# A change to a kernel

A Trainium2 kernel in Tile. Each change is traced through the code before it is run; then its result is given, and at the end why.

## The inputs

From the reference program:

~~~python
D_MODEL = 1024
BATCH = 1
SEQ = 256
DEPTH = 2
CTX_LEN = 256
GRID_W = 64
EPS = 1e-6
ROPE_BASE = 10000.0
Q_BLOCK = 128
MLA_HEADS = 8
MLA_Q_RANK = 384
MLA_KV_RANK = 256
MLA_NOPE = 64
MLA_ROPE = 32
MLA_V = 64
MLA_SCALE = (MLA_NOPE + MLA_ROPE) ** -0.5
GLA_HEADS = 4
GLA_DK = 64
GLA_DV = 128
GLA_GATE_RANK = 16
GLA_GATE_TAU = 16.0
GLA_CHUNK = 64
GLA_QK_W = GLA_HEADS * GLA_DK
GLA_V_W = GLA_HEADS * GLA_DV
NA_HEADS = 8
NA_HEAD_DIM = 64
NA_KH = 8
NA_KW = 16
NA_W = NA_HEADS * NA_HEAD_DIM
NA_SCALE = NA_HEAD_DIM ** -0.5
FFN_HIDDEN = ((8 * D_MODEL + 3 * 256 - 1) // (3 * 256)) * 256
N_BRANCH = 3
MLA_OUT_W = MLA_HEADS * MLA_V
A_SPLITS = (MLA_Q_RANK, MLA_KV_RANK, MLA_ROPE)
B_SPLITS = (GLA_QK_W, GLA_QK_W, GLA_V_W, GLA_V_W, GLA_GATE_RANK, GLA_GATE_RANK)
C_SPLITS = (NA_W, NA_W, NA_W)
GROUP_SPLITS = (sum(A_SPLITS), sum(B_SPLITS), sum(C_SPLITS), N_BRANCH * D_MODEL)
IN_WIDTH = sum(GROUP_SPLITS)
kernel_name = "hybrid_mla_gla_natten_adaln_trunk"
~~~

The reference program's inputs, by name, type and shape:

~~~text
x: float32 [1, 256, 1024]
c: float32 [1, 1024]
ctx: float32 [1, 256, 1024]
c_ctx: float32 [1024]
w_mod: float32 [2, 1024, 6144]
b_mod: float32 [2, 6144]
norm1_w: float32 [2, 1024]
w_in: float32 [2, 1024, 6848]
mla_q_norm_w: float32 [2, 384]
mla_kv_norm_w: float32 [2, 256]
mla_w_q_up: float32 [2, 384, 768]
mla_w_kv_up: float32 [2, 256, 1024]
gla_w_gate_f: float32 [2, 16, 256]
gla_b_gate_f: float32 [2, 256]
gla_w_gate_b: float32 [2, 16, 256]
gla_b_gate_b: float32 [2, 256]
gla_norm_w: float32 [2, 128]
na_rpb: float32 [2, 8, 15, 31]
w_a_o: float32 [2, 512, 1024]
w_b_o: float32 [2, 512, 1024]
w_c_o: float32 [2, 512, 1024]
w_out: float32 [2, 1024, 1024]
norm2_w: float32 [2, 1024]
w_ffn_in: float32 [2, 1024, 5632]
w_ffn_out: float32 [2, 2816, 1024]
final_norm_w: float32 [1024]
~~~

## The kernel

This version passes the check below. Parts that the changes do not touch are left out, as marked.

~~~python
from contextlib import ExitStack
import numpy as np
import concourse.bass as bass
import concourse.tile as tile
from concourse import mybir
from concourse._compat import with_exitstack
F32 = mybir.dt.float32
F32R = mybir.dt.float32r
I32 = mybir.dt.int32
U32 = mybir.dt.uint32
AF = mybir.ActivationFunctionType
ALU = mybir.AluOpType
AX = mybir.AxisListType
L = 2
D = 1024
KD = 8
NT = 512
EPS = 1e-6
MLA_SCALE = 96.0 ** -0.5
HID = 22
CAPS = {"s": 70, "raw": 3, "hi": 3, "lo": 3, "wm": 2, "sm": 24, "b": 8}
# ... lines 22 to 30 stand in the diff
    z = 0
    for i in range(3):
        u.append(("in", [(k, z + 128 * i, 128) for k in range(8)]))
    for i in range(2):
        u.append(("in", [(k, 384 + 128 * i, 128) for k in range(8)]))
    u.append(("misc", None))
    for n in range(EARLY):
        u.append(("in", [(k, 3776 + 128 * n, 128) for k in range(8)]))
    qt = []
    for a in range(2):
        qt += [("n", 4 * a), ("n", 4 * a + 2), ("r", 4 * a)]
    for i in range(3):
        u.append(("qup", qt[2 * i : 2 * i + 2]))
    u.append(("kup", None))
    u.append(("vup", None))
    for c0 in (2752, 2240):
        for i in range(4):
            u.append(("in", [(k, c0 + 128 * i, 128) for k in range(8)]))
    for g in range(2):
        for half in range(2):
            u.append(("in", [(4 * half + k, 3264 + 256 * g, 256) for k in range(4)]))
    for br, mat in ((0, "a"), (2, "c"), (1, "b")):
        if br == 2:
            for i in range(2):
                u.append(("in", [(k, 672 + 128 * i, 128) for k in range(8)]))
            for i in range(2):
                u.append(("in", [(k, 928 + 128 * i, 128) for k in range(8)]))
            for c0 in (1184, 1696):
                for g in range(2):
                    for half in range(2):
                        u.append(("in", [(4 * half + k, c0 + 256 * g, 256) for k in range(4)]))
        for n in range(0, 8, 2):
            if br or n >= EARLY:
                u.append(("in", [(k, 3776 + 1024 * br + 128 * n, 128) for k in range(8)]))
            u.append((mat, [(k, 128 * (n + j), 128) for j in range(2) for k in range(4)]))
            if br or n >= EARLY:
                u.append(("in", [(k, 3776 + 1024 * br + 128 * (n + 1), 128) for k in range(8)]))
    for n in range(8):
        u.append(("out", [(k, 128 * n, 128) for k in range(8)]))
    for gi, (j0, j1) in enumerate(GROUPS):
        for j in range(j0, j1):
            u.append(("f1", [(k, 128 * j, 128) for k in range(8)]))
            u.append(("f1", [(k, 2816 + 128 * j, 128) for k in range(8)]))
# ... lines 74 to 85 left out
class _View:
# ... lines 87 to 89 left out
    def shape(self):
        return [self.p1 - self.p0] + list(self.cols.shape)
# ... lines 92 to 146 left out
TABLE = {AF.Exp: 0, AF.Tanh: 0, AF.Ln: 5, AF.Silu: 18}
SEM = {("pe", "pe"): 0.0, ("act", "act"): 130.0, ("dve", "dve"): 125.0, ("act", "dve"): 140.0, ("dve", "act"): 140.0,
       ("pe", "act"): 210.0, ("pe", "dve"): 210.0, ("act", "pe"): 230.0, ("dve", "pe"): 230.0}
class _Plan:
# ... lines 151 to 154 left out
    def tile(self, tag, shape, dtype, name, space="sbuf"):
# ... lines 156 to 161 left out
    def record(self, eng, name, args, kw):
# ... lines 163 to 166 left out
        if "out" in kw:
            w.append(kw["out"])
            rest = list(args)
        else:
            w.append(args[0])
            rest = list(args[1:])
# ... lines 173 to 213 left out
        if eng == "pe":
            self.last_pe = op.idx
            rows = w[0].p1 - w[0].p0
            if name == "matmul" and r[0].dtype == F32 and rows <= 64:
                if self.lead and w[0].p0 not in self.lead:
                    op.cost = 56.0 if rows > 32 else 27.0
                    self.lead.add(w[0].p0)
# ... lines 221 to 227 left out
    def price(eng, name, w, r, kw):
# ... lines 229 to 242 left out
        if eng == "act":
            c = (50 if psum else 95) + 0.833 * n
            for k in ("bias", "scale"):
# ... lines 246 to 254 left out
    def schedule(self):
# ... lines 256 to 338 left out
        while done < n:
# ... lines 340 to 386 left out
            for x in list(wake):
# ... lines 388 to 444 left out
def tile_trunk(ctx: ExitStack, tc: tile.TileContext, xin, wst, wm0, wmt, cbc_in, ct_in, cols_in, fin_in,
# ... lines 446 to 449 left out
    def slab(name, dt=F32, shape=None):
        return nc.tile("s", shape or [128, 512], dt, name)
    def wtile(tag, name, dt=F32, shape=None):
        return nc.tile(tag, shape or [128, 1024], dt, name)
    def small(name):
        return nc.tile("sm", [128, 8], F32, name)
    def bank(name, shape=None):
        return nc.tile("b", shape or [128, 512], F32, name, "psum")
    if True:
# ... lines 459 to 479 left out
        def take(n_units=1):
            r = []
            for i in range(state["pos"], state["pos"] + n_units):
                idx, n = seq[i]
                raw = wtile("raw", f"raw{i}")
                nc.sync.dma_start(raw[:, :n], wst[idx, :, :n])
                hi = wtile("hi", f"hi{i}", F32R)
                lo = wtile("lo", f"lo{i}", F32R)
                split_to(hi[:, :n], lo[:, :n], raw[:, :n])
                r.append((hi, lo))
            state["pos"] += n_units
            return r if n_units > 1 else r[0]
# ... lines 492 to 500 left out
        for k in range(KD):
# ... lines 502 to 513 left out
        zero, one = zc[:, 0:1], zc[:, 1:2]
        warm = slab("warm")
        nc.vector.memset(warm, 0.0)
        wps = bank("warm", [128, 512])
        for _ in range(3):
            nc.tensor.matmul(wps, warm[:, 0:128], warm, start=True, stop=True)
        nc.scalar.activation(zc[:, 2:3], zero, AF.Silu, bias=zero)
# ... lines 521 to 523 left out
        def mod_finish(l, chunk, vs=(0, 1)):
            s = slice(8 * chunk, 8 * chunk + 8)
            for v in vs:
                nc.vector.tensor_tensor(out=md[l][:, v, s], in0=md[l][:, v, s], in1=cols[l][:, 21 + 8 * chunk : 29 + 8 * chunk], op=ALU.add)
                if chunk in (1, 4):
                    w = 0 if chunk == 1 else 1
                    nc.vector.scalar_tensor_tensor(out=Acol[l][:, v, 8 * w : 8 * w + 8], in0=md[l][:, v, s], scalar=1.0,
                                                   in1=cols[l][:, 8 * w : 8 * w + 8], op0=ALU.add, op1=ALU.mult)
# ... lines 532 to 534 left out
        def mod_jobs(l, chunks, vs):
            jobs = []
            tiles = {}
            def load(m):
                t = wtile("wm", f"wm{l}_{m}")
# ... lines 540 to 557 left out
        def drive(mains, filler=None, ftotal=1.0, mods=()):
            total = float(sum(c for c, _ in mains))
            done, fdone = 0.0, 0.0
            mods = list(mods)
            nm, mi = len(mods), 0
            for _, g in mains:
                for c in g():
                    done += c
                    while filler is not None and fdone < ftotal * done / total:
                        f = next(filler, None)
                        if f is None:
                            filler = None
                        else:
                            fdone += f
                    nc.pinned = True
                    while mi < nm and mi < nm * done / total:
                        mods[mi]()
                        mi += 1
                    nc.pinned = False
            if filler is not None:
                for _ in filler:
                    pass
            while mi < nm:
                mods[mi]()
                mi += 1
        def gemm(ps, lhs, rhs, ks, width):
            n = len(ks)
            c = 0
            for i, k in enumerate(ks):
                lh, ll = lhs(k)
                rh, rl = rhs(k)
                nc.tensor.matmul(ps, lh, rh, start=(i == 0), stop=False)
                nc.tensor.matmul(ps, lh, rl, start=False, stop=False)
                nc.tensor.matmul(ps, ll, rh, start=False, stop=(i == n - 1))
                c += 3 * max(107, width * 0.42)
                if i % 2 == 1 and i < n - 1:
                    yield c
                    c = 0
            yield c
        def split_to(hi, lo, src):
            nc.scalar.copy(hi, src)
            nc.vector.tensor_tensor(out=lo, in0=src, in1=hi.bitcast(F32), op=ALU.subtract)
        def rsqrt(src, scale, n, name):
            v = small(name + "v")[:, :n]
            a = small(name + "a")[:, :n]
            b = small(name + "b")[:, :n]
            y = small(name + "y")[:, :n]
            nc.vector.tensor_scalar(out=v, in0=src, scalar1=scale, scalar2=EPS, op0=ALU.mult, op1=ALU.add)
            nc.vector.tensor_scalar(out=y.bitcast(I32), in0=v.bitcast(I32), scalar1=-0.5, scalar2=float(0x5F3759DF), op0=ALU.mult, op1=ALU.add)
            for _ in range(3):
                nc.vector.tensor_tensor(out=a, in0=y, in1=y, op=ALU.mult)
                nc.vector.scalar_tensor_tensor(out=b, in0=a, scalar=-0.5, in1=v, op0=ALU.mult, op1=ALU.mult)
                nc.vector.scalar_tensor_tensor(out=y, in0=b, scalar=1.5, in1=y, op0=ALU.add, op1=ALU.mult)
            return y
        def rstd(accs, n, scale, name):
            ps = bank(name + "p", [128, 512])
# ... lines 614 to 617 left out
        def spread(y, n, name):
# ... lines 619 to 621 left out
            bc = bank(name + "b", [128, 512])
            nc.tensor.matmul(bc[:, :n], ones, dg[:, :n], start=True, stop=True)
            return bc
        def rstd_bc(accs, n, scale, name, res):
            y = rstd(accs, n, scale, name)
            yield 900
            res.append(spread(y, n, name))
            yield 900
        def square_acc(accs, src, i, n, name, apart=True):
            t = slab(name)[:, : src.shape[-1]]
            nc.scalar.activation(t, src, AF.Square, bias=zero)
            if 0 < i < n - 1 or (i == n - 1 and not apart):
                nc.vector.tensor_tensor(out=accs[0], in0=accs[0], in1=t, op=ALU.add)
            else:
                accs.append(t)
        def norm_mod(l, which, v, c0, n, acc, hs, uh, ul, name, res=None):
            res = [] if res is None else res
            yield from rstd_bc(acc, n, 1.0 / D, name, res)
            bc = res[0]
            sh0 = 0 if which == 0 else 24
            for k in range(KD):
                t = slab(f"{name}t{k}")[:, :n]
                hi, lo, sh = uh[k][:, c0 : c0 + n], ul[k][:, c0 : c0 + n], md[l][:, v, sh0 + k : sh0 + k + 1]
                nc.vector.scalar_tensor_tensor(out=t, in0=hs[k][:, c0 : c0 + n], scalar=Acol[l][:, v, 8 * which + k : 8 * which + k + 1],
                                               in1=bc[:, :n], op0=ALU.mult, op1=ALU.mult)
                nc.scalar.activation(hi, t, AF.Identity, bias=sh)
                nc.vector.scalar_tensor_tensor(out=lo, in0=t, scalar=sh, in1=hi.bitcast(F32), op0=ALU.add, op1=ALU.subtract)
            yield 100
        def softmax_items(lat_only, S_fn, V, heads, bias_fn, fin_fn, name):
            items = [(hp, s, q, e) for hp in range(heads // 2) for s in range(1 if lat_only else 2) for q in range(2) for e in range(2)]
            P, PT, PO = {}, {}, {}
            def st_S(it):
# ... lines 654 to 657 left out
                ps = bank(f"{name}s{hh}_{s}_{q}", [128, 512])
# ... lines 659 to 661 left out
                m = small("m")
                nc.vector.tensor_reduce(out=m[:, 1:2], in_=ps[:, :nk], op=ALU.max, axis=AX.X, negate=True)
                p = slab(f"{name}p{hh}_{s}_{q}")
                nc.scalar.activation(p[:, :nk], ps[:, :nk], AF.Exp, bias=m[:, 1:2], accum_out=m[:, 2:3])
# ... lines 666 to 669 left out
            def st_T(it):
# ... lines 671 to 675 left out
                ps = bank(f"{name}t{hp}_{s}_{q}_{e}", [128, 4, 128])
                for k in range(n):
                    nc.tensor.transpose(ps[:, k], p[:, 128 * k : 128 * k + 128], ident)
                for a in range(n // 2):
                    nc.scalar.copy(PT[hp, s, e][a][:, :, 128 * q : 128 * q + 128], ps[:, 2 * a : 2 * a + 2])
                return 107 * n
            def st_O(hp, s):
                n = 4 if s == 0 else 2
                if s == 0:
                    PO[hp] = bank(f"{name}o{hp}")
                pt = [PT.pop((hp, s, e)) for e in range(2)]
                for k in range(n):
                    for e in range(2):
                        c = 128 * hp + 64 * e
                        nc.tensor.matmul(PO[hp][64 * e : 64 * e + 64, 256 * s : 256 * s + 256], V[2 * s + k][:, c : c + 64], pt[e][k // 2][:, k % 2],
                                         start=(k == 0), stop=(k == n - 1))
                if s == 1 or lat_only:
                    w = 256 if lat_only else 512
                    fin_fn(hp, PO.pop(hp)[:, :w], w)
                return 429 * n
            n = len(items)
            pend = []
            for i in range(n + 4):
                if i < n:
                    yield st_S(items[i])
                if 2 <= i < n + 2:
                    it = items[i - 2]
                    yield st_T(it)
                    if it[2] == 1 and it[3] == 1:
                        pend.append((i + 1, it[0], it[1]))
                if pend and pend[0][0] <= i:
                    _, hp, s = pend.pop(0)
                    yield st_O(hp, s)
            for _, hp, s in pend:
                yield st_O(hp, s)
        NF = 5
        fw, fr = {}, {}
        wrow = {}
        def x_mod(k, v):
            c = slice(256 * v, 256 * v + 256)
            nc.scalar.activation(xt[k][:, c], xt[k][:, c], AF.Identity, scale=Acol[0][:, v, k : k + 1], bias=md[0][:, v, k : k + 1])
        def load_rows(k):
# ... lines 718 to 724 stand in the diff
                    nc.sync.dma_start(t, wm0[k, half])
                    wrow[k, half] = [t[:, j] for j in range(4)]
                else:
                    t = [slab(f"wmr{i}{e}", shape=[128, 2, 256]) for e in "ab"]
                    for e in range(2):
                        nc.sync.dma_start(t[e], wm0[k, half, :, 2 * e : 2 * e + 2])
                    wrow[k, half] = [t[j // 2][:, j % 2] for j in range(4)]
        def load_first(half):
            for i in range(NF):
                t = slab(f"fr{i}")
                nc.sync.dma_start(t, wst[i, :, 512 * half : 512 * half + 512])
                fr[i, half] = t
        def split_first(half):
            for i in range(NF):
                hi, lo = slab(f"fh{i}", F32R), slab(f"fl{i}", F32R)
                split_to(hi, lo, fr.pop((i, half)))
                fw[i, half] = (hi, lo)
        def row_mods(k):
            c = cols[0]
            if k >= KD - VMODS:
                for half in range(2):
                    m = 8 * (1 - half) + k
                    for v in range(2):
                        nc.vector.scalar_tensor_tensor(out=junk, in0=wrow[k, half], scalar=1.0, in1=cbc[:, v], op0=ALU.mult, op1=ALU.mult,
                                                       accum_out=md[0][:, v, m : m + 1])
                    nc.vector.tensor_scalar(out=md[0][:, :, m], in0=md[0][:, :, m], scalar1=c[:, 21 + m : 22 + m], scalar2=None, op0=ALU.add)
                nc.vector.tensor_scalar(out=Acol[0][:, :, k], in0=md[0][:, :, 8 + k], scalar1=1.0, scalar2=c[:, k : k + 1], op0=ALU.add, op1=ALU.mult)
                return
            ps = bank(f"mr{k}", [128, 512])
            for half in range(2):
                for j in range(4):
                    nc.tensor.matmul(ps[32 * j : 32 * j + 32, 0:256], ctp[:, 4 * half + j], wrow[k, half][j], start=(half == 0), stop=(half == 1))
            row = slab(f"mrow{k}")
            nc.scalar.copy(row[:, 0:256], ps[:, 0:256])
            pt = bank(f"mt{k}", [128, 2, 2])
            for i in range(2):
                nc.tensor.matmul(pt[:, i], row[:, 128 * i : 128 * i + 128], sel, start=True, stop=True)
            nc.vector.tensor_scalar(out=md[0][:, :, 8 + k], in0=pt[:, 0], scalar1=c[:, 29 + k : 30 + k], scalar2=None, op0=ALU.add)
            nc.vector.tensor_scalar(out=Acol[0][:, :, k], in0=md[0][:, :, 8 + k], scalar1=1.0, scalar2=c[:, k : k + 1], op0=ALU.add, op1=ALU.mult)
            nc.vector.tensor_scalar(out=md[0][:, :, k], in0=pt[:, 1], scalar1=c[:, 21 + k : 22 + k], scalar2=None, op0=ALU.add)
        uh = [slab(f"uh0_{k}", F32R) for k in range(KD)]
        ul = [slab(f"ul0_{k}", F32R) for k in range(KD)]
        xt = [None] * KD
# ... lines 768 to 772 left out
        nc.scalar.activation(cbc[:, 0], cbc[:, 0], AF.Silu, bias=zero)
        nc.scalar.activation(cbc[:, 1], cbc[:, 1], AF.Silu, bias=zero)
# ... lines 775 to 780 left out
        for k in range(KD):
            square_acc(accs, h[k], k, KD, f"sq0_{k}")
# ... lines 783 to 793 left out
        nc.scalar.activation(ctp[:, :, 0:2], ct, AF.Silu, bias=zero)
        sel = small("sel")[:, 0:2]
        nc.vector.tensor_tensor(out=sel, in0=ident[:, 0:2], in1=ident[:, 32:34], op=ALU.add)
        for i in (64, 96):
            nc.vector.tensor_tensor(out=sel, in0=sel, in1=ident[:, i : i + 2], op=ALU.add)
# ... lines 799 to 803 left out
        zps = [bank(f"zf{i}") for i in range(NF)]
        for k in range(KD):
# ... lines 806 to 808 left out
            if k + 1 < KD:
# ... lines 810 to 819 left out
            if k + 1 < KD:
                x_scaled(k + 1)
            split_to(uh[k], ul[k], xt[k])
            ws = [[x[:, 128 * (k % 4) : 128 * (k % 4) + 128] for x in fw[i, k // 4]] for i in range(NF)]
            for i in range(NF):
                nc.tensor.matmul(zps[i], ws[i][0], uh[k], start=(k == 0), stop=False)
                nc.tensor.matmul(zps[i], ws[i][1], uh[k], start=False, stop=False)
            for i in range(NF):
                nc.tensor.matmul(zps[i], ws[i][0], ul[k], start=False, stop=(k == KD - 1))
# ... lines 829 to 834 left out
        for l in range(L):
            last = l == L - 1
            NQ = 256 if last else 512
# ... lines 838 to 841 left out
            nc.scalar.copy(gw[0:98], gwr[0:98])
            nc.vector.tensor_scalar(out=gwr[64:98], in0=gwr[64:98], scalar1=const[64:98, 2048:2049], scalar2=None, op0=ALU.mult)
            nc.vector.scalar_tensor_tensor(out=gw[64:98], in0=gw[64:98].bitcast(F32), scalar=const[64:98, 2049:2050], in1=gwr[64:98],
                                           op0=ALU.mult, op1=ALU.add)
# ... lines 846 to 848 left out
            def fm(n, evac, nk=8, hi=uh, lo=ul, cols_n=128):
                def g():
                    w = take()
                    ps = bank("z")
                    yield from gemm(ps[:cols_n, :n], lambda k: (w[0][:, cols_n * k : cols_n * (k + 1)], w[1][:, cols_n * k : cols_n * (k + 1)]),
                                    lambda k: (hi[k][:, :n], lo[k][:, :n]), range(nk), n)
                    evac(ps)
                return (nk * 3 * max(107, n * 0.42), g)
            def tm(ntok, evac):
                def g():
                    w = take(2)
                    for t in range(ntok):
                        ps = bank("zt")
                        yield from gemm(ps[:, :256], lambda k: (uh[k][:, 128 * t : 128 * t + 128], ul[k][:, 128 * t : 128 * t + 128]),
                                        lambda k: (w[k // 4][0][:, 256 * (k % 4) : 256 * (k % 4) + 256], w[k // 4][1][:, 256 * (k % 4) : 256 * (k % 4) + 256]),
                                        range(8), 256)
                        evac(t, ps)
# ... lines 866 to 868 left out
            def ev_qd(i):
                def e(ps):
                    square_acc(accq, ps[:, :NQ], i, 3, f"sqq{i}", False)
                    t = slab(f"qf{i}")
                    nc.scalar.activation(t[:, :NQ], ps[:, :NQ], AF.Identity, bias=zero, scale=cl[:, 16 + i : 17 + i])
                    qf.append(t)
                return e
            def ev_kd(i):
                def e(ps):
                    square_acc(acck, ps, i, 2, f"sqk{i}", False)
                    t = slab(f"kf{i}")
                    nc.scalar.activation(t, ps, AF.Identity, bias=zero, scale=cl[:, 19 + i : 20 + i])
# ... lines 881 to 884 left out
            def rope(x, r, n):
# ... lines 886 to 889 left out
                nc.vector.tensor_tensor(out=x[r, :256], in0=x[r, :256], in1=sw[r, :256], op=ALU.add)
            def ev_misc(ps):
                nc.scalar.copy(lra[0:32], ps[0:32])
                nc.vector.tensor_tensor(out=lra[32:64], in0=ps[0:32], in1=lra[0:32].bitcast(F32), op=ALU.subtract)
                nc.scalar.copy(lra[64:96], lra[0:32].bitcast(F32))
                nc.scalar.activation(lra[96:98], const[96:98, 1024:1536], AF.Identity, bias=one[96:98], scale=0.0)
# ... lines 896 to 898 left out
                nc.scalar.copy(kr[0:32], x[0:32])
                nc.scalar.copy(kr[32:64], kr[0:32].bitcast(F32))
# ... lines 901 to 903 left out
            def ev_nk(ps):
                a, b, lo = slab("nka", F32R), slab("nkb", F32R), slab("nkl", F32R)
                for t, r, z in ((a, up, dn), (b, dn, up)):
                    nc.scalar.copy(t[r], ps[r])
                    nc.vector.tensor_tensor(out=lo[r], in0=ps[r], in1=t[r].bitcast(F32), op=ALU.subtract)
                    nc.scalar.copy(t[z], t[r].bitcast(F32))
# ... lines 910 to 922 left out
            else:
                drive([fm(NQ, ev_qd(i)) for i in range(3)] + [fm(512, ev_kd(i)) for i in range(2)],
                      filler=fills, ftotal=8000.0)
            qn = [(slab(f"qnh{i}", F32R), slab(f"qnl{i}", F32R)) for i in range(3)]
            kn = [(slab(f"knh{i}", F32R), slab(f"knl{i}", F32R)) for i in range(2)]
            def norms():
                r = []
                yield from rstd_bc(accq, NQ, 1.0 / 384, "nq", r)
                for i in range(3):
                    nc.vector.tensor_tensor(out=qf[i][:, :NQ], in0=qf[i][:, :NQ], in1=r[0][:, :NQ], op=ALU.mult)
                    split_to(qn[i][0][:, :NQ], qn[i][1][:, :NQ], qf[i][:, :NQ])
                yield 500
                r = []
                yield from rstd_bc(acck, 512, 1.0 / 256, "nk", r)
                for i in range(2):
                    nc.vector.tensor_tensor(out=kf[i], in0=kf[i], in1=r[0], op=ALU.mult)
                    split_to(kn[i][0], kn[i][1], kf[i])
                yield 500
            gates = {}
            def ev_gate(key):
                def e(ps):
                    t = slab("gt")
                    nc.scalar.activation(t[:, :NQ], ps[:, :NQ], AF.Tanh, bias=zero, scale=0.5)
                    gates[key] = t
                return e
            drive([fm(512, ev_misc, cols_n=64)] + [fm(NQ, ev_gate((0, n))) for n in range(EARLY)], filler=norms(), ftotal=6500.0)
            q2, qr, k2, kl = {}, {}, {}, {}
            vm = []
            def per_head(d, hh, name):
                if last and hh % 2:
# ... lines 953 to 957 left out
            def qup():
# ... lines 959 to 962 left out
                for i, (kind, h0) in enumerate(tiles):
                    if i % 2 == 0:
                        w = take()
                    o = 384 * (i % 2)
                    ps = bank("qu")
                    yield from gemm(ps[:, :NQ], lambda k: (w[0][:, o + 128 * k : o + 128 * k + 128], w[1][:, o + 128 * k : o + 128 * k + 128]),
# ... lines 969 to 975 left out
                    else:
# ... lines 977 to 979 left out
                        split_to(xh[:, :NQ], xl[:, :NQ], x[:, :NQ])
                        for j in range(4):
# ... lines 982 to 985 left out
                            nc.scalar.copy(t(slice(64, 96)), xh[b, :NQ].bitcast(F32))
            def kup():
                w = take()
                for i in range(4):
                    ps = bank("ku")
                    yield from gemm(ps, lambda k: (w[0][:, 256 * i + 128 * k : 256 * i + 128 * k + 128], w[1][:, 256 * i + 128 * k : 256 * i + 128 * k + 128]),
                                    lambda k: kn[k], range(2), 512)
                    kl[i] = slab("kl", F32R)
                    for j, (r, z) in enumerate(((up, dn), (dn, up))):
                        t = k2[2 * i + j] = slab("k2", F32R)
                        nc.scalar.copy(t[r], ps[r])
                        nc.vector.tensor_tensor(out=kl[i][r], in0=ps[r], in1=t[r].bitcast(F32), op=ALU.subtract)
                        nc.scalar.copy(t[z], t[r].bitcast(F32))
            def vup():
                w = take()
                for t in range(4):
                    ps = bank("vu")
                    yield from gemm(ps, lambda k: (kn[k][0][:, 128 * t : 128 * t + 128], kn[k][1][:, 128 * t : 128 * t + 128]),
                                    lambda k: (w[0][:, 512 * k : 512 * k + 512], w[1][:, 512 * k : 512 * k + 512]), range(2), 512)
                    v = slab(f"vm{t}")
                    nc.scalar.copy(v, ps)
                    vm.append(v)
            drive([(11700, qup), (5200, kup), (5200, vup)])
# ... lines 1009 to 1019 left out
            def ev_v(dst, g):
                def e(t, ps):
                    if dst[t] is None:
                        dst[t] = slab("tv")
                    nc.scalar.copy(dst[t][:, 256 * g : 256 * g + 256], ps[:, :256])
                return e
            def ev_g(g):
                def e(t, ps):
# ... lines 1028 to 1031 left out
                    nc.scalar.activation(th[:, :256], ps[:, :256], AF.Tanh, bias=zero, scale=0.5)
                    nc.vector.scalar_tensor_tensor(out=d, in0=th[:, :256], scalar=1.0, in1=ps[:, :256], op0=ALU.add, op1=ALU.mult)
# ... lines 1034 to 1037 left out
            def ev_dup(dst, i, n, scale):
                def e(ps):
                    for j in range(2):
                        t = slab("gqk")
                        src = ps[64 * j : 64 * j + 64, :n]
                        if scale == 1.0:
                            nc.scalar.copy(t[0:64, :n], src)
# ... lines 1045 to 1050 left out
            def gla_decays():
                las, sp = [], []
                for t in range(4):
                    ps = bank("gz", [128, 512])
# ... lines 1055 to 1057 left out
                    nc.scalar.activation(a, ps, AF.Abs, bias=zero)
                    nc.vector.tensor_scalar(out=la, in0=ps, scalar1=0.0, scalar2=None, op0=ALU.min)
                    nc.scalar.activation(a, a, AF.Exp, bias=zero, scale=-1.0)
                    las.append(la)
                    sp.append(a)
                    yield 860
                for la, a in zip(las, sp):
                    nc.scalar.activation(a, a, AF.Ln, bias=one)
                    nc.vector.tensor_tensor(out=la, in0=la, in1=a, op=ALU.subtract)
                yield las
            dec = const_tile([128, 4, 8], F32, "dec", f"dec{l}")
            def gla_prep(las):
                for hh in range(4):
                    ps = bank("gc", [128, 512])
# ... lines 1072 to 1076 left out
                    nc.scalar.activation(ec, ps, AF.Exp, bias=zero)
                    nc.scalar.activation(ei, ps, AF.Exp, bias=zero, scale=-1.0)
# ... lines 1079 to 1083 left out
                    yield 1800
            def fin_A(i, ps, w):
                yA[0][i], yA[1][i] = slab("yah", F32R), slab("yal", F32R)
                split_to(yA[0][i][:, :w], yA[1][i][:, :w], ps)
            def fill1():
                yield from softmax_items(last, mla_S, vm, 8, None, fin_A, "ma")
            mains = [fm(512, ev_nk) for _ in range(4)] + [fm(NQ, ev_nq) for _ in range(4)] + [tm(4, ev_v(nv, g)) for g in range(2)]
            if l == 0:
                mods = mod_jobs(0, (2, 3, 4, 5), (0, 1))
            else:
                mods = mod_jobs(1, (2, 3, 4, 5), (0,))
            drive(mains, filler=fill1(), ftotal=52000.0 if not last else 34000.0, mods=mods[:12])
            macc = [None] * 8
            mh, ml = [None] * 8, [None] * 8
            def merge(bi, y):
                def pair():
                    early = cnt[0] < EARLY and bi == 0
                    if not early:
                        yield from fm(NQ, ev_gate((bi, cnt[0])))[1]()
                    wpj = take()
                    for j in range(2):
                        n = cnt[0]
                        cnt[0] += 1
                        if j == 1 and not early:
                            yield from fm(NQ, ev_gate((bi, n)))[1]()
                        ps = bank("proj")
                        o = 512 * j
                        yield from gemm(ps[:, :NQ], lambda k: (wpj[0][:, o + 128 * k : o + 128 * k + 128], wpj[1][:, o + 128 * k : o + 128 * k + 128]),
                                        lambda k: (y[0][k][:, :NQ], y[1][k][:, :NQ]), range(4), NQ)
                        gt = gates.pop((bi, n))
                        if bi == 0:
                            macc[n] = slab("macc")
                            nc.vector.scalar_tensor_tensor(out=macc[n][:, :NQ], in0=gt[:, :NQ], scalar=1.0, in1=ps[:, :NQ], op0=ALU.add, op1=ALU.mult)
                        else:
                            nc.vector.scalar_tensor_tensor(out=gt[:, :NQ], in0=gt[:, :NQ], scalar=1.0, in1=ps[:, :NQ], op0=ALU.add, op1=ALU.mult)
                            nc.vector.tensor_tensor(out=macc[n][:, :NQ], in0=macc[n][:, :NQ], in1=gt[:, :NQ], op=ALU.add)
                        if bi == 2:
                            mh[n], ml[n] = slab("mh", F32R), slab("ml", F32R)
                            split_to(mh[n][:, :NQ], ml[n][:, :NQ], macc[n][:, :NQ])
# ... lines 1123 to 1135 left out
            def na_bias(ps, hh, q):
# ... lines 1137 to 1140 left out
                nc.vector.tensor_tensor(out=ps[:, :256], in0=ps[:, :256], in1=nbias[hh][:, q], op=ALU.add)
            def fin_C(i, ps, w):
                yCf[i] = slab("ycf")
                nc.scalar.copy(yCf[i][:, :w], ps)
            def fill2():
                yield from softmax_items(last, na_S, nv, 8, na_bias, fin_C, "na")
            mains = merge(0, yA)
            mains += [fm(NQ, ev_dup(qq, i, NQ, 0.125)) for i in range(2)] + [fm(512, ev_dup(kk, i, 512, 1.0)) for i in range(2)]
            drive(mains, filler=fill2(), ftotal=52000.0 if not last else 34000.0, mods=mods[12:20])
            yB = ([None] * 4, [None] * 4)
            def gla():
                las = None
                for r in gla_decays():
                    if isinstance(r, list):
                        las = r
                    else:
                        yield r
                yield from gla_prep(las)
# ... lines 1159 to 1166 left out
                ctx_out = not last
                def kv(t):
                    ps = bank("gkt", [128, 4, 128])
# ... lines 1170 to 1172 left out
                    nc.scalar.copy(kt, ps)
                    yield 430
                    for half in range(2):
                        r = slice(64 * half, 64 * half + 64)
                        c = 2 * t + half
                        pk = bank("gkv", [128, 4, 128])
# ... lines 1179 to 1184 left out
                        yield 860
                def att(t):
                    w = slice(128 * t, 128 * t + 128)
                    a = slab("gatt")
                    for d in range(2):
                        r = slice(64 * d, 64 * d + 64)
                        ps = bank("gat", [128, 4, 128])
# ... lines 1192 to 1194 left out
                        yield 860
                    nc.vector.tensor_tensor(out=a, in0=bufs[0], in1=bufs[1], op=ALU.add)
# ... lines 1197 to 1199 left out
                def scan(cs_f, cs_b, Sp, first):
# ... lines 1201 to 1204 left out
                    for cf, cb in zip(cs_f, cs_b):
                        for d, c in ((0, cf), (1, cb)):
# ... lines 1207 to 1209 left out
                            else:
# ... lines 1211 to 1213 left out
                                else:
                                    for hh in range(4):
                                        nc.vector.scalar_tensor_tensor(out=Sp[c][r, hh], in0=src[r, hh], scalar=dec[r, hh, cp_ : cp_ + 1],
                                                                       in1=kvs[cp_][r, hh], op0=ALU.mult, op1=ALU.add)
                            st[d] = (Sp[c], c)
                    return (st[0], st[1])
                def o_tile(t):
                    po = bank("go", [128, 4, 128])
                    for hh in range(4):
                        nc.tensor.matmul(po[:, hh], atts[t][:, 128 * hh : 128 * hh + 128], gv[t][:, 128 * hh : 128 * hh + 128], start=True, stop=False)
                        for half in range(2):
                            c = 2 * t + half
                            nc.tensor.matmul(po[64 * half : 64 * half + 64, hh], qq[hh][:, 64 * c : 64 * c + 64], Sp[c][:, hh], start=False, stop=True)
                    ss = small("gss")
                    jk = slab("gjk")
                    for hh in range(4):
                        nc.scalar.activation(jk[:, 128 * hh : 128 * hh + 128], po[:, hh], AF.Square, bias=zero, accum_out=ss[:, hh : hh + 1])
# ... lines 1231 to 1238 left out
                for cf in ([4, 5, 6, 7], [0, 1, 2, 3]):
                    tt = (cf[0] // 2, cf[0] // 2 + 1)
                    for t in tt:
                        yield from kv(t)
                        if t in ts:
                            yield from att(t)
                    st = scan(cf, cf[::-1], Sp, st)
                    for t in tt:
                        if t in ts:
                            o_tile(t)
                            yield 2600
# ... lines 1250 to 1252 left out
                for hh in range(4):
                    ps = bank("gyT", [128, 4, 128])
# ... lines 1255 to 1257 left out
                    split_to(yB[0][hh][:, :NQ], yB[1][hh][:, :NQ], ps.rearrange("p a b -> p (a b)")[:, :NQ])
                    yield 430
            nc.vector.tensor_scalar(out=gn, in0=gn, scalar1=0.5, scalar2=None, op0=ALU.mult)
            def split_C():
                for i in range(4):
                    yC[0][i], yC[1][i] = slab("ych", F32R), slab("ycl", F32R)
                    split_to(yC[0][i][:, :NQ], yC[1][i][:, :NQ], yCf[i][:, :NQ])
                    yCf[i] = None
                yield 1
            mains = [tm(4, ev_v(gv, g)) for g in range(2)] + [tm(nq, ev_g(g)) for g in range(2)]
            drive(mains + [(1, split_C)] + merge(1, yC), filler=gla(), ftotal=42000.0 if not last else 28000.0, mods=mods[20:26])
            drive(merge(2, yB), mods=mods[26:])
            if not last:
                h = []
                for k in range(KD):
                    t = slab(f"h{k}")
                    nc.sync.dma_start(t, xin[k])
                    h.append(t)
            acc2 = ([], [])
            uh = [slab(f"uf{k}", F32R) for k in range(KD)]
            ul = [slab(f"ug{k}", F32R) for k in range(KD)]
            def resid(n, ps, c0, w, col, acc, nm):
                nc.vector.scalar_tensor_tensor(out=h[n][:, c0 : c0 + w], in0=ps, scalar=col, in1=h[n][:, c0 : c0 + w], op0=ALU.mult, op1=ALU.add)
                if acc is not None:
                    square_acc(acc, h[n][:, c0 : c0 + w], n, KD, nm, last or c0 > 0)
            def wout(v, acc):
                c0 = 256 * v
                def mk(n):
                    def g():
                        w = take()
                        ps = bank("wo")
                        yield from gemm(ps[:, :256], lambda k: (w[0][:, 128 * k : 128 * k + 128], w[1][:, 128 * k : 128 * k + 128]),
                                        lambda k: (mh[k][:, c0 : c0 + 256], ml[k][:, c0 : c0 + 256]), range(8), 256)
                        resid(n, ps[:, :256], c0, 256, gh[l][:, v, n : n + 1], acc, "n2sq")
                        if last:
                            raw_mod(n)
                    return g
                return [(2600, mk(n)) for n in range(8)]
            if last:
                rh = [slab(f"rh{k}", F32R) for k in range(KD)]
                rl = [slab(f"rl{k}", F32R) for k in range(KD)]
            def raw_mod(k):
                a, sh = Acol[l][:, 0, 8 + k : 9 + k], md[l][:, 0, 24 + k : 26 + k]
                nc.scalar.activation(rh[k][:, 256:258], sh, AF.Identity, bias=zero)
                nc.vector.tensor_tensor(out=rl[k][:, 256:258], in0=sh, in1=rh[k][:, 256:258].bitcast(F32), op=ALU.subtract)
                nc.scalar.activation(rh[k][:, :256], h[k][:, :256], AF.Identity, bias=zero, scale=a)
                nc.vector.scalar_tensor_tensor(out=rl[k][:, :256], in0=h[k][:, :256], scalar=a, in1=rh[k][:, :256].bitcast(F32),
                                               op0=ALU.mult, op1=ALU.subtract)
            drive(wout(0, acc2[0]))
            if not last:
                drive(wout(1, acc2[1]), filler=norm_mod(l, 1, 0, 0, 256, acc2[0], h, uh, ul, f"n2l{l}"), ftotal=4000.0)
                pend = norm_mod(l, 1, 1, 256, 256, acc2[1], h, uh, ul, f"n2c{l}")
            else:
                rbc = []
                for _ in norm_mod(l, 1, 0, 0, 256, acc2[0], h, uh, ul, f"n2l{l}", rbc):
                    pass
                pend = None
                rn = slab("rn")
# ... lines 1316 to 1351 stand in the diff
                    wt = take()
                    ps = bank("fo")
                    yield from gemm(ps[:, c0 : c0 + w], lambda j: (wt[0][:, 128 * (j - j0) : 128 * (j - j0) + 128], wt[1][:, 128 * (j - j0) : 128 * (j - j0) + 128]),
                                    lambda j: (hid[j][0][:, c0 : c0 + w], hid[j][1][:, c0 : c0 + w]), range(j0, j1), w)
                    for v in range(2):
                        a, b = max(c0, 256 * v), min(c0 + w, 256 * v + 256)
                        if b > a:
# ... lines 1359 to 1366 stand in the diff
            drive([ffn_in_tile(j) for j in range(8, 15)], mods=mods[6:12])
            drive([ffn_out_tile(1, n, 0, NQ, None) for n in range(8)])
            for j in range(8, 15):
                del hid[j]
            drive([ffn_in_tile(j) for j in range(15, 22)], mods=mods[12:])
            acc1 = ([], [])
            drive([ffn_out_tile(2, n, 0, 256, acc1[0]) for n in range(8)])
            if not last:
                uh2 = [slab(f"uh1_{k}", F32R) for k in range(KD)]
                ul2 = [slab(f"ul1_{k}", F32R) for k in range(KD)]
                drive([ffn_out_tile(2, n, 256, 256, acc1[1]) for n in range(8)],
                      filler=norm_mod(l + 1, 0, 0, 0, 256, acc1[0], h, uh2, ul2, "n1l"), ftotal=4000.0)
                pre = norm_mod(l + 1, 0, 1, 256, 256, acc1[1], h, uh2, ul2, "n1c")
                uh, ul = uh2, ul2
        fdiag = []
        for i in range(2):
            t = slab(f"fdiag{i}")
            for k in range(4):
                nc.vector.tensor_scalar(out=t[:, 128 * k : 128 * k + 128], in0=ident, scalar1=fin[:, 4 * i + k : 4 * i + k + 1], scalar2=None, op0=ALU.mult)
            fdiag.append(t)
        po = [[bank(f"fin{j}_{i}") for i in range(2)] for j in range(2)]
        y = rstd(acc1[0], 256, 1.0 / D, "nf")
        for k in range(KD):
            c = slice(128 * (k % 4), 128 * (k % 4) + 128)
            for j in range(2):
                nc.tensor.matmul(po[j][k // 4][:, c], h[k][:, 128 * j : 128 * j + 128], fdiag[k // 4][:, c], start=True, stop=True)
        for j in range(2):
            for i in range(2):
                t = slab(f"o{j}_{i}")
                if i == 0:
                    nc.scalar.activation(t, po[j][i], AF.Copy, scale=y[:, j : j + 1])
                else:
                    nc.vector.tensor_scalar(out=t, in0=po[j][i], scalar1=y[:, j : j + 1], scalar2=None, op0=ALU.mult)
                nc.sync.dma_start(out[128 * j : 128 * j + 128, 512 * i : 512 * i + 512], t)
    sb = ctx.enter_context(tc.tile_pool(name="sb", bufs=1))
    ps = ctx.enter_context(tc.tile_pool(name="ps", bufs=1, space=bass.MemoryType.PSUM))
    nc.emit(tc.nc, tc, sb, ps)
def _constants(np):
    p = np.arange(128)
    c = np.zeros((128, 2050), np.float32)
    c[:, 0:128] = np.eye(128)
    c[:, 128:256] = 1.0
# ... lines 1409 to 1424 left out
def _layout(np, inp):
# ... lines 1426 to 1458 left out
    wm = f["w_mod"]
    a["wm0"] = wm[0][:, :2048].reshape(2, 4, 128, 2, 8, 128)[:, :, :, ::-1].transpose(4, 0, 2, 1, 3, 5).reshape(8, 2, 128, 4, 256)
    a["wmt"] = wm.transpose(0, 2, 1).reshape(L, 48, 128, 1024)
# ... lines 1462 to 1488 left out
def kernel(**inputs):
# ... lines 1490 to 1492 left out
    from concourse import mybir as _mybir
    from concourse.bass_utils import run_bass_kernel_spmd as _run
# ... lines 1495 to 1507 left out
~~~

## The check

Each version is built for the chip and then run in the instruction-level simulator with its race detector on. The run must end, and the outputs must be finite and agree with the reference within bounds. A version can fail by a data race, a semaphore race, a deadlock, NaN or inf, wrong values, a read of memory that it has not written, or a refusal by the build. The simulator fills memory that was never written with NaN and refuses most reads of bytes that still belong to an earlier tile. Tile gives a tile its slot at its first write; tiles of one tag take their slots in the order in which the code first writes them, while other ready work may be reordered; a deadlock over slots is found when the kernel is built.

## Change 1, to the kernel above

~~~diff
--- before.py
+++ after.py
@@ -22,9 +22,9 @@
 HORIZON = {"s": 30000.0, "b": 12000.0, "sm": 20000.0}
 SWITCH = 3000.0
 EARLY = 4
-RAW = 2
+RAW = 3
+FT0 = 6000.0
 VMODS = 1
-VTAGS = ("wm", "wm")
 GROUPS = ((0, 8), (8, 15), (15, 22))
 def layer_units(l):
     u = []
@@ -718,7 +718,7 @@
             for half in range(2):
                 i = 2 * k + half
                 if k >= KD - VMODS:
-                    wrow[k, half] = wtile(VTAGS[i - 2 * (KD - VMODS)], f"wm0_{i}")
+                    wrow[k, half] = wtile("wm", f"wm0_{i}")
                     nc.sync.dma_start(wrow[k, half], wmt[0, 8 * (1 - half) + k])
                 elif i < 9:
                     t = wtile(("raw", "hi", "lo")[i % 3], f"wmr{i}", shape=[128, 4, 256])
@@ -1316,36 +1316,48 @@
                 nc.scalar.copy(rn[:, :256], rbc[0][:, :256])
             mh = ml = macc = None
             hid = {}
+            def ffn_gemm(ws, ps, c0, w, raw):
+                ah, al = (rh, rl) if raw else (uh, ul)
+                return gemm(ps[:, c0 : c0 + w], lambda k: (ws[0][:, 128 * k : 128 * k + 128], ws[1][:, 128 * k : 128 * k + 128]),
+                            lambda k: (ah[k][:, c0 : c0 + w], al[k][:, c0 : c0 + w]), range(8), w)
+            def ffn_hidden(j, pgt, pu, raw):
+                hh, hl = slab("hh", F32R), slab("hl", F32R)
+                t = slab("ft")
+                if raw:
+                    sc = small("rsc")
+                    nc.scalar.copy(sc[:, 0:1], pgt[:, 256:257])
+                    nc.vector.tensor_copy(sc[:, 1:2], pu[:, 256:257])
+                    g, u = slab("rg"), slab("ru")
+                    nc.vector.tensor_tensor(out=g[:, :256], in0=pgt[:, :256], in1=rn[:, :256], op=ALU.mult)
+                    nc.scalar.activation(t[:, :256], g[:, :256], AF.Silu, bias=sc[:, 0:1])
+                    nc.vector.tensor_tensor(out=u[:, :256], in0=pu[:, :256], in1=rn[:, :256], op=ALU.mult)
+                    nc.vector.scalar_tensor_tensor(out=t[:, :256], in0=u[:, :256], scalar=sc[:, 1:2], in1=t[:, :256], op0=ALU.add, op1=ALU.mult)
+                else:
+                    nc.scalar.activation(t[:, :NQ], pgt[:, :NQ], AF.Silu, bias=zero)
+                    nc.vector.tensor_tensor(out=t[:, :NQ], in0=t[:, :NQ], in1=pu[:, :NQ], op=ALU.mult)
+                split_to(hh[:, :NQ], hl[:, :NQ], t[:, :NQ])
+                hid[j] = (hh, hl)
             def ffn_in_tile(j):
                 def g():
                     wg, wu = take(2)
                     pgt, pu = bank("fg"), bank("fu")
-                    halves = [(0, 256), (256, 256)] if (j == 0 and not last) else [(0, NQ)]
-                    hh, hl = slab("hh", F32R), slab("hl", F32R)
-                    t = slab("ft")
                     raw = last and j < RAW
-                    if raw:
-                        halves = [(0, 258)]
-                    ah, al = (rh, rl) if raw else (uh, ul)
-                    for c0, w in halves:
-                        for ww, ps in ((wg, pgt), (wu, pu)):
-                            yield from gemm(ps[:, c0 : c0 + w], lambda k: (ww[0][:, 128 * k : 128 * k + 128], ww[1][:, 128 * k : 128 * k + 128]),
-                                            lambda k: (ah[k][:, c0 : c0 + w], al[k][:, c0 : c0 + w]), range(8), w)
-                    if raw:
-                        sc = small("rsc")
-                        nc.scalar.copy(sc[:, 0:1], pgt[:, 256:257])
-                        nc.vector.tensor_copy(sc[:, 1:2], pu[:, 256:257])
-                        g, u = slab("rg"), slab("ru")
-                        nc.vector.tensor_tensor(out=g[:, :256], in0=pgt[:, :256], in1=rn[:, :256], op=ALU.mult)
-                        nc.scalar.activation(t[:, :256], g[:, :256], AF.Silu, bias=sc[:, 0:1])
-                        nc.vector.tensor_tensor(out=u[:, :256], in0=pu[:, :256], in1=rn[:, :256], op=ALU.mult)
-                        nc.vector.scalar_tensor_tensor(out=t[:, :256], in0=u[:, :256], scalar=sc[:, 1:2], in1=t[:, :256], op0=ALU.add, op1=ALU.mult)
-                    else:
-                        nc.scalar.activation(t[:, :NQ], pgt[:, :NQ], AF.Silu, bias=zero)
-                        nc.vector.tensor_tensor(out=t[:, :NQ], in0=t[:, :NQ], in1=pu[:, :NQ], op=ALU.mult)
-                    split_to(hh[:, :NQ], hl[:, :NQ], t[:, :NQ])
-                    hid[j] = (hh, hl)
+                    for ww, ps in ((wg, pgt), (wu, pu)):
+                        yield from ffn_gemm(ww, ps, 0, 258 if raw else NQ, raw)
+                    ffn_hidden(j, pgt, pu, raw)
                 return (48 * max(107, NQ * 0.42), g)
+            def ffn_in_first():
+                def g():
+                    ws = list(take(2)) + [take()]
+                    ps = [bank(n) for n in ("fg", "fu", "fg")]
+                    for c0 in (0, 256):
+                        for i in range(3):
+                            yield from ffn_gemm(ws[i], ps[i], c0, 256, False)
+                    ffn_hidden(0, ps[0], ps[1], False)
+                    wu, pu = take(), bank("fu")
+                    yield from ffn_gemm(wu, pu, 0, 512, False)
+                    ffn_hidden(1, ps[2], pu, False)
+                return (96 * 215, g)
             def ffn_out_tile(gi, n, c0, w, acc):
                 j0, j1 = GROUPS[gi]
                 def g():
@@ -1359,8 +1371,11 @@
                             resid(n, ps[:, a:b], a, b - a, md[l][:, v, 40 + n : 41 + n], acc, "n1sq")
                 return ((j1 - j0) * 3 * max(107, w * 0.42), g)
             mods = mod_jobs(1, (0, 1), (0, 1)) if l == 0 else []
-            drive([ffn_in_tile(0)], filler=pend, ftotal=8000.0)
-            drive([ffn_in_tile(j) for j in range(1, 8)], mods=mods[:6])
+            if last:
+                drive([ffn_in_tile(j) for j in range(8)])
+            else:
+                drive([ffn_in_first()], filler=pend, ftotal=FT0)
+                drive([ffn_in_tile(j) for j in range(2, 8)], mods=mods[:6])
             drive([ffn_out_tile(0, n, 0, NQ, None) for n in range(8)])
             for j in range(0, 8):
                 del hid[j]
~~~

### Trace

1. Hunks in order.
 - Header: `RAW` 2 to 3, new `FT0 = 6000.0`, and `VTAGS` removed.
 - `load_rows`: the tag expression becomes the literal `"wm"`.
 - FFN: new helpers `ffn_gemm` (banks fg/fu; operands uh/ul or rh/rl) and `ffn_hidden` (slabs hh, hl, ft, rg, ru; small rsc). `ffn_in_tile` is rebuilt on them. New `ffn_in_first` uses four weight units, banks fg, fu, fg, then fu.
 - Drive calls: the last layer drives tiles 0..7 in one call. Layer 0 drives `ffn_in_first` with `pend` and `FT0`, then tiles 2..7 with `mods[:6]`.

2. `VTAGS`. With `VMODS = 1` and `KD = 8`, the branch is taken for k=7, so i is 14 and 15. The old index was i - 14, giving 0 and 1, both "wm". The literal is identical, and "wm" has 2 slots for the two tiles. No other printed line names `VTAGS`.

3. Does `ffn_in_first` take the right weights? `layer_units` appends for each j the unit at `128 * j` (gate) and then the one at `2816 + 128 * j` (up). The order is gate0, up0, gate1, up1. `take(2)` returns the list r with gate0 and up0; `take()` returns the single pair for gate1. So `ws` holds gate0, up0, gate1, and the later `take()` gives up1. `ffn_hidden(0, ps[0], ps[1], False)` gets gate0 and up0; `ffn_hidden(1, ps[2], pu, False)` gets gate1 and up1. The following drive starts at j=2, whose gate unit is next. The last layer consumes two units per tile for j=0..7. Unit order holds in both layers.

4. Are uh/ul columns 256:512 recorded as written before they are read? In layer 0, `pend` is the v=1 norm with c0=256, run only as filler. Had it not reached its loop by the second half, unwritten columns would be read.
 - Each gemm at width 256 adds 6 × 107.52 = 645.12 per yield, with 4 yields (after i=1, 3, 5 and the end). Total is 96 × 215 = 20640.
 - First yield: done = 645, 6000 × 645/20640 = 187.5 > 0, so the first `next` runs `rstd` and returns 900.
 - The second `next` needs done > 3096. The fifth yield has 3225.6, giving 937.7, so `spread` runs and fdone = 1800.
 - The third `next` needs done > 6192. The ninth yield has 5806 (1687.8), not enough. The tenth has 6451.2, giving 1875.3, so the whole k loop of `norm_mod` is recorded and 100 is returned.
 - The c0=0 phase has 3 gemms, 12 yields, ending at 7741. The tenth precedes its end.
 All eight uh and ul second halves are therefore recorded before the first c0=256 matmul, with two yields of margin. A smaller `FT0` would fail: by yield 12 it needs above 1800 × 20640/7741, about 4799. 6000 clears it.

5. First halves: `norm_mod(l, 1, 0, 0, 256, ...)` is the filler of `wout(1)`, and `drive` drains a leftover filler by `for _ in filler`. Columns 0:256 are written before `ffn_in_first`. The up1 gemm reads 0:512, both halves complete.

6. PSUM flags. In bank ps[0], columns 0:256 run start to stop over 24 matmuls; later columns 256:512 begin with start=True. The Trainium skill's PSUM page says `first_mm` clears the has_written bits of the whole bank, not the data. Are two groups ever open in one bank? The c0 loop is outermost and each `yield from ffn_gemm` ends before the next, so the column 0:256 group is closed when the second starts in that bank. Only stored data is needed then, and it stays. The filler's matmuls go to its own banks. How the planner orders PE work is in left-out lines; within the printed recording no group is interleaved. Width 512 fp32 fills exactly one bank, and 258 fits.

7. Bank count: three held ws banks, plus the norm's p and b banks, make 5 of 8. When pu of up1 is allocated, ps[0] and ps[1] have just had their readers recorded in `ffn_hidden(0)`; even if unreleased, the count is 4 plus at most the norm's two. No circular need arises.

8. Weight slots: raw, hi and lo have 3 each. Three units are held across both halves. Does anything that unblocks the second half need a fourth weight slot? The filler is `norm_mod`, which uses slabs, smalls and banks, no `take`. No mods are passed in this drive, so "wm" is untouched too. The fourth `take()` is recorded after all reads of ws[0], so its slot is freed by matmuls already recorded ahead of it. The wait goes backward in recording order only. The scheduler's own body is left out.

9. `ffn_hidden` against the removed body. Non-raw: Silu from PSUM into t, then t × pu on VectorE, with one PSUM tensor input each. The raw lines are the same text. `split_to` sources t in SBUF. hh, hl, t are now requested after the gemms, each written before being read. All widths are `:NQ`; in layer 0 that is 512, all columns of ps[0..2] and pu written. In the last layer, raw fills 258 columns and reads 0:256 and column 256. Non-raw fills 256.

10. `RAW = 3`. Tile j=2 in the last layer now multiplies by rh/rl. Those columns are written by `raw_mod(n)` for all eight n in `wout(0)`: `:256` and `256:258`. rn is copied before the FFN. The result (raw × rstd + shift column) equals W applied to h·a·rstd + sh, so j=2 is algebraically the same, with the same hi/lo precision. Does keeping rh/rl longer exhaust slabs? h 8, uh/ul 16, rh/rl 16, rn 1, hid at j=2 at most 6, t, g, u 3: 50 of 70, plus the norm's t up to 8: 58. Room remains.

11. Names: `rh` is evaluated only where raw is true, hence only in the last layer. `ffn_gemm` binds ah/al when called, and uh is rebound only at the layer's end after the drives. The comprehension over `("fg","fu","fg")` and reuse of bank names match other repeated names like `bank("z")`. The lambdas close over function parameters, not a loop variable.

12. Mods: `mods[:6]` runs in six tiles instead of seven; `drive` finishes the remainder with `while mi < nm`. Later slices 6:12 and 12: are unchanged, and in the last layer the list is empty.

13. Weighing: no fault has followed. The riskiest new access is the c0=256 gemm's read of uh/ul, closed by `while filler is not None and fdone < ftotal * done / total` at the tenth yield. What remains is the unseen planner under slot pressure with three weights held. The forecast is a pass.

Verdict before the run: it passes the check (chance of passing: 92 in 100).

### Result

The version passed the check.

## Why change 1 passed

A near version read memory that it had not written, or went out of bounds:

~~~text
RuntimeError: Attempt to read data for sbuf tensor uf0_5929 (id: 922) accessed memory that's potentially conflicting with
  - macc_2573 (line 443, id: 452)
~~~

From that version to this one:

~~~diff
--- before.py
+++ after.py
@@ -24,7 +24,6 @@
 EARLY = 4
 RAW = 3
-FT0 = 4000.0
+FT0 = 6000.0
 VMODS = 1
-VTAGS = ("wm", "wm")
 GROUPS = ((0, 8), (8, 15), (15, 22))
 def layer_units(l):
@@ -720,5 +719,5 @@
                 i = 2 * k + half
                 if k >= KD - VMODS:
-                    wrow[k, half] = wtile(VTAGS[i - 2 * (KD - VMODS)], f"wm0_{i}")
+                    wrow[k, half] = wtile("wm", f"wm0_{i}")
                     nc.sync.dma_start(wrow[k, half], wmt[0, 8 * (1 - half) + k])
                 elif i < 9:
~~~

The easiest place to break is the second half of uh/ul in layer 0. `pend = norm_mod(l, 1, 1, 256, 256, ...)` writes columns 256:512 only as filler, while `for c0 in (0, 256):` reads them in its second trip. The rule comes from the code, `fdone < ftotal * done / total`, and from the check's refusal to read another tile's bytes.

Twelve yields of 645.12 bring `done` to 7741.44 of 20640 before the first c0=256 matmul is recorded. The filler writes uh/ul in its third step, which needs `ftotal * done / total` above 1800. With `FT0 = 6000.0` that happens at the tenth yield (about 1875). With 4000.0 the twelfth reaches only about 1500, and the step comes at the fifteenth yield, inside the second trip.

The near version's message fits. `uf0_5929` already had its slot from the first half's write, and its unwritten columns lay over bytes of `macc_2573`, which the simulator names as the conflict. The other differing lines cannot matter: `VTAGS` held "wm" twice.

The kernel before the change was protected by `ftotal=8000.0` over a total of 48 × 215.04: its half-way point gave 4000, well above 1800.

The trace in hindsight. Step 4 decided it. Its recount holds: 645.12 per yield, third step at the tenth yield, threshold about 4799, so 4000 fails and 6000 clears.

One step is false. Step 11 says "uh is rebound only at the layer's end after the drives"; uh is also rebound by `uh = [slab(f"uf{k}", F32R) for k in range(KD)]`, ahead of the FFN drives. The conclusion survives, since that comes before any `ffn_gemm` call of the same layer.

Steps 6, 7 and 8 rested partly on the left-out planner, and step 10's slab total on printed tiles alone. The pass settles for the simulator that banks, weight slots and slabs suffice and that no accumulation group was broken. Chip behaviour is not run.

To carry over. When a producer runs as paced filler beside its consumer, compute from the yields, total and budget whether its writing step is recorded before the first dependent read.
